# A change to a kernel

A Trainium2 kernel in raw Bass. Each change is traced through the code before it is run; then its result is given, and at the end why.

## The inputs

From the reference program:

~~~python
D_MODEL = 2048
BATCH = 1
SEQ = 256
DEPTH = 1
CHUNK = 64
Q_BLOCK = 128
D_MIX = D_MODEL
M_HEADS = 4
M_DV = D_MIX // 2 // M_HEADS
M_DQK = M_DV // 2
M_QK = 2 * M_HEADS * M_DQK
CONV_W = 4
A_HEADS = 4
A_DV = D_MIX // 2 // A_HEADS
A_DQK = A_DV // 2
D_FF = -(-8 * D_MODEL // (3 * 256)) * 256
RMS_EPS = 1e-6
NEG = -1e30
IN_SIZES = (M_QK, M_HEADS * M_DV, M_HEADS * M_DV, M_HEADS, M_HEADS,
            A_HEADS * 2 * A_DQK, A_HEADS * 2 * A_DQK, A_HEADS * A_DV)
N_IN = sum(IN_SIZES)
kernel_name = 'hymba_mlstm_diffattn_block'
_drawn_inputs = setup_inputs
def setup_inputs(seed: int = 0) -> dict:
    key = jax.random.key(seed)
    ks = jax.random.split(key, 20)
    f32 = jnp.float32
    def nrm(k, shape, scale):
        return jax.random.normal(k, shape, f32) * scale
    return {
        'x': nrm(ks[0], (BATCH, SEQ, D_MODEL), 1.0),
        'norm1_w': 1.0 + nrm(ks[1], (DEPTH, D_MODEL), 0.02),
        'w_in': nrm(ks[2], (DEPTH, D_MODEL, N_IN), D_MODEL ** -0.5),
        'conv_w': nrm(ks[3], (DEPTH, CONV_W, M_QK), CONV_W ** -0.5),
        'conv_b': nrm(ks[4], (DEPTH, M_QK), 0.02),
        'i_bias': nrm(ks[5], (DEPTH, M_HEADS), 0.1),
        'f_bias': jnp.linspace(3.0, 6.0, M_HEADS, dtype=f32)[None, :] + nrm(ks[6], (DEPTH, M_HEADS), 0.1),
        'm_norm_w': 1.0 + nrm(ks[7], (DEPTH, M_HEADS, M_DV), 0.02),
        'q_norm_w': 1.0 + nrm(ks[8], (DEPTH, A_DQK), 0.02),
        'k_norm_w': 1.0 + nrm(ks[9], (DEPTH, A_DQK), 0.02),
        'lambda_q1': nrm(ks[10], (DEPTH, A_DQK), 0.1),
        'lambda_k1': nrm(ks[11], (DEPTH, A_DQK), 0.1),
        'lambda_q2': nrm(ks[12], (DEPTH, A_DQK), 0.1),
        'lambda_k2': nrm(ks[13], (DEPTH, A_DQK), 0.1),
        'a_norm_w': 1.0 + nrm(ks[14], (DEPTH, A_HEADS, A_DV), 0.02),
        'w_out': nrm(ks[15], (DEPTH, D_MIX, D_MODEL), D_MIX ** -0.5),
        'norm2_w': 1.0 + nrm(ks[16], (DEPTH, D_MODEL), 0.02),
        'w_gate': nrm(ks[17], (DEPTH, D_MODEL, D_FF), D_MODEL ** -0.5),
        'w_up': nrm(ks[18], (DEPTH, D_MODEL, D_FF), D_MODEL ** -0.5),
        'w_down': nrm(ks[19], (DEPTH, D_FF, D_MODEL), D_FF ** -0.5),
    }
def setup_inputs(seed=0):
    import zlib
    import numpy as np
    out = dict(_drawn_inputs(seed))
    spreads = {}
    factors = {'conv_b': 8.0,
     'i_bias': 8.0,
     'm_norm_w': 8.0,
     'q_norm_w': 4.743,
     'k_norm_w': 4.469,
     'a_norm_w': 5.546,
     'norm2_w': 4.558}
    for name, (base, spread) in spreads.items():
        noise = np.random.default_rng([zlib.crc32(name.encode()), seed]).standard_normal(out[name].shape)
        drawn = base * np.exp(spread * noise) if base else spread * noise
        out[name] = __import__('jax').numpy.asarray(drawn.astype(out[name].dtype))
    for name, factor in factors.items():
        out[name] = (out[name] * factor).astype(out[name].dtype)
    return out
~~~

## The kernel

This version passes the check below. Parts that the changes do not touch are left out, as marked.

~~~python
import math
from contextlib import ExitStack
import numpy as np
import concourse.bass as bass
from concourse import mybir
F32 = mybir.dt.float32
F32R = mybir.dt.float32r
ALU = mybir.AluOpType
ACT = mybir.ActivationFunctionType
AX = mybir.AxisListType
P = 128
SEQ = 256
TT = SEQ // P
D = 2048
KT = D // P
D_FF = 5632
KF = D_FF // P
NG = 512
CH = 2 * NG
HEADS = 4
DQK = 128
DV = 256
CONV_W = 4
EPS = 1e-6
NEG = -1e30
LAM_INIT = 0.8 - 0.6 * math.exp(-0.3 * 0)
SCALE = DQK ** -0.5
RAW = 4
SPLIT = 4
WARM = 8
C_MQK, C_MV, C_MO, C_IF = 0, 1024, 2048, 3072
C_AQ, C_AK, C_AV = 3080, 4104, 5128
G_AQ, G_AK, G_AV, G_MQ, G_MK, G_MV, G_MO = 0, 2, 4, 6, 7, 8, 10
IN_COLS = [C_AQ + NG * g for g in range(6)] + [NG * g for g in range(6)]
IF_W = 16
GC = KT // 2
IN_CHUNKS = len(IN_COLS) * GC
OUT0 = IN_CHUNKS
OUT_GROUPS = D // NG
FF0 = OUT0 + OUT_GROUPS * GC
FF_SLICES = D_FF // NG
FF_CHUNKS = 2 * GC
DOWN0 = FF0 + FF_SLICES * FF_CHUNKS
CHUNKS = DOWN0 + 2 * KF
R_N1, R_N2, R_MN, R_AN, R_CW, R_CB, R_QN, R_KN, R_LAM = 0, 16, 32, 40, 48, 80, 88, 89, 90
N_PAR = 94
AT_GATES, AT_GATE_TURN, AT_ROWS, AT_COLS = 10, 14, 18, 28
AT_SCORE = [39 + 5 * h for h in range(HEADS)]
AT_PT = [p + 4 for p in AT_SCORE]
AT_PV = [p + 5 for p in AT_SCORE]
AT_Y = [p + 7 for p in AT_SCORE]
AT_CONV = [GC * (G_MQ + 1) + 7, GC * (G_MK + 1) + 7]
AT_MS = [73 + 4 * h for h in range(HEADS)]
AT_MPV = [p + 4 for p in AT_MS]
AT_MY = [94, 99]
LAG = 3
def hybrid_block_kernel(nc, x, x_turned, params, gate_bias, gate_w, weights, out):
    ctx = ExitStack()
    with ctx:
        def sb(name, shape, dt=F32, stack=ctx, parts=P):
            return stack.enter_context(nc.sbuf_tensor(name, [parts] + shape, dt))
        def sem(name):
            return ctx.enter_context(nc.semaphore(name))
        res = sb("res", [TT, D])
# ... lines 65 to 67 left out
        w_hi = sb("w_hi", [SPLIT, CH], F32R)
        w_lo = sb("w_lo", [SPLIT, CH], F32R)
# ... lines 70 to 156 left out
        mix.close()
        ff = ExitStack()
        hid_hi = sb("hid_hi", [KF, SEQ], F32R, ff)
        sb("hid_pad", [1024], F32, ff)
        hid_lo = sb("hid_lo", [KF, SEQ], F32R, ff)
        ff.close()
        acc = [ctx.enter_context(nc.psum_tensor(f"acc{i}", [P, NG], F32)) for i in range(4)]
        aux = [ctx.enter_context(nc.psum_tensor(f"aux{i}", [P, NG], F32)) for i in range(4)]
        first_landed = sem("first_landed")
        first_hi = sem("first_hi")
        first_lo = sem("first_lo")
        warm_ready = sem("warm_ready")
        raw_landed = [sem(f"raw_landed{s}") for s in range(RAW)]
        hi_done = sem("hi_done")
        lo_done = sem("lo_done")
        chunk_used = sem("chunk_used")
        acc_free = sem("acc_free")
        x_landed = [sem(f"x_landed{b}") for b in range(4)]
        xt_landed = [sem(f"xt_landed{b}") for b in range(5)]
        par_landed = sem("par_landed")
        wif_landed = sem("wif_landed")
        bias_landed = sem("bias_landed")
        zeroed = sem("zeroed")
        const_ready = sem("const_ready")
        ident_ready = sem("ident_ready")
        x_hi_done = sem("x_hi_done")
        x_lo_done = sem("x_lo_done")
        gate_sums_ready = sem("gate_sums_ready")
        gates_summed = sem("gates_summed")
        turned = sem("turned")
        scaled_ready = sem("scaled_ready")
        turn_hi = sem("turn_hi")
        turn_lo = sem("turn_lo")
        x_squared = sem("x_squared")
        x_tot = sem("x_tot")
        x_root = sem("x_root")
        r1_ready = sem("r1_ready")
# ... lines 194 to 241 left out
        x1_ready = sem("x1_ready")
        x1_squared = sem("x1_squared")
        x1_tot = sem("x1_tot")
        x1_root = sem("x1_root")
        r2_ready = sem("r2_ready")
        gate_act = sem("gate_act")
        hid_ready = sem("hid_ready")
        hid_turned = sem("hid_turned")
        hid_hi_done = sem("hid_hi_done")
        hid_lo_done = sem("hid_lo_done")
        bank_done = sem("bank_done")
        out_ready = sem("out_ready")
        out_stored = sem("out_stored")
        act_step = sem("act_step")
        dve_step = sem("dve_step")
        w_t = weights.rearrange("c p n -> p c n")
        x_t = x[0].rearrange("(t p) n -> p t n", p=P)
        out_t = out[0].rearrange("(t p) n -> p t n", p=P)
        xt_parts = (slice(0, 2), slice(2, 4), slice(4, 8), slice(8, 12), slice(12, 16))
        block = ctx.enter_context(nc.Block())
        @block.sync
        def _(sp):
            def load(n, slot):
                sp.dma_start(w_raw[:, slot:slot + 1, :], w_t[:, n, :]).then_inc(raw_landed[slot], 16)
            sp.dma_start(xt[:, xt_parts[0], :], x_turned[:, xt_parts[0], :]).then_inc(xt_landed[0], 16)
            sp.dma_start(w_raw[:, 0:1, 0:NG], w_t[:, 0:1, 0:NG]).then_inc(first_landed, 16)
            sp.dma_start(w_raw[:, 0:1, NG:CH], w_t[:, 0:1, NG:CH]).then_inc(raw_landed[0], 16)
            for n in range(1, 8):
                if n < 5:
                    sp.dma_start(xt[:, xt_parts[n], :], x_turned[:, xt_parts[n], :]).then_inc(xt_landed[n], 16)
                if n >= RAW:
                    c = slice(NG * (n - RAW), NG * (n - RAW + 1))
                    sp.dma_start(res[:, :, c], x_t[:, :, c]).then_inc(x_landed[n - RAW], 16)
                    sp.wait_ge(lo_done, n - (RAW - 1))
                load(slice(n, n + 1), n % RAW)
            with sp.Fori(2, CHUNKS // RAW) as i:
                for k in range(RAW):
                    sp.wait_ge(lo_done, i * RAW + (k - (RAW - 1)))
                    load(bass.ds(i * RAW + k, 1), k)
            for j in range(8):
                col, t = NG * (j // 2), j % 2
                sp.wait_ge(out_ready, j + 1)
                sp.dma_start(out_t[:, t, col:col + NG], res[:, t, col:col + NG]).then_inc(out_stored, 16)
            sp.wait_ge(out_stored, 16 * 8)
        @block.gpsimd
        def _(pool):
            pool.memset(ident[:], 0.0).then_inc(zeroed, 1)
            pool.wait_ge(zeroed, 1)
            pool.affine_select(out=ident[:], in_=ident[:], compare_op=ALU.not_equal, fill=1.0, base=0,
                               pattern=[[-1, P]], channel_multiplier=1).then_inc(ident_ready, 1)
            pool.memset(causal[:], 0.0).then_inc(zeroed, 1)
            pool.memset(chunk_mask[:], 0.0).then_inc(zeroed, 1)
            pool.memset(select[:], 0.0).then_inc(zeroed, 1)
            pool.memset(ones[:], 1.0).then_inc(const_ready, 1)
            pool.memset(zero_row[:], 0.0).then_inc(const_ready, 1)
            pool.memset(mv[:, :, :, DV:DV + 1], 1.0).then_inc(const_ready, 1)
            pool.memset(eps, EPS).then_inc(const_ready, 1)
            pool.memset(one_col, 1.0).then_inc(const_ready, 1)
            pool.wait_ge(zeroed, 4)
            pool.affine_select(out=causal[:, 0:P], in_=causal[:, 0:P], compare_op=ALU.is_ge, fill=NEG,
                               base=0, pattern=[[1, P]], channel_multiplier=-1).then_inc(const_ready, 1)
            pool.affine_select(out=chunk_mask[:], in_=chunk_mask[:], compare_op=ALU.is_ge, fill=NEG,
                               base=-64, pattern=[[0, 2], [0, 64]], channel_multiplier=1).then_inc(const_ready, 1)
            pool.affine_select(out=select[:], in_=select[:], compare_op=ALU.not_equal, fill=1.0, base=0,
                               pattern=[[-1, HEADS], [0, P]], channel_multiplier=1).then_inc(const_ready, 1)
            pool.memset(w_if_parts[:, KT * IF_W:].bitcast(F32), 0.0).then_inc(const_ready, 1)
            pool.dma_start(w_if[:], gate_w).then_inc(wif_landed, 16)
            pool.dma_start(bias_if[:], gate_bias).then_inc(bias_landed, 16)
        CONSTS = 9
        parts = (slice(0, P), slice(P, P + SEQ))
        def wif_half(j):
            return w_if_parts[:, 0:KT * IF_W].rearrange("p (k c) -> p k c", k=KT)[:, :, 8 * j:8 * j + 8]
        @block.tensor
        def _(pe):
            def chunk(n, slot, banks, kts, width, hi, lo, first, last, by_bank=False, is_first=False):
                pe.wait_ge(*((first_lo, 1) if is_first else (lo_done, n + 1)))
                for j in range(width):
                    for kk, k in enumerate(kts):
                        if is_first and kk:
                            pe.wait_ge(x_lo_done, 2)
                            pe.wait_ge(lo_done, 1)
                        cols = slice(NG * (kk * width + j), NG * (kk * width + j + 1))
                        for t in range(TT):
                            tok = slice(P * t, P * (t + 1))
                            bank = banks[t][j]
                            pe.matmul(bank[:], hi[:, k, tok], w_lo[:, slot, cols],
                                      start=first and kk == 0, stop=False)
                            pe.matmul(bank[:], lo[:, k, tok], w_hi[:, slot, cols], start=False, stop=False)
                            mm = pe.matmul(bank[:], hi[:, k, tok], w_hi[:, slot, cols], start=False,
                                           stop=last and kk == len(kts) - 1)
                            if by_bank:
                                mm.then_inc(bank_done, 1)
                if not by_bank:
                    mm.then_inc(chunk_used, 1)
            def turn(src, banks, done):
                for t in range(TT):
                    for b in range(4):
                        mm = pe.transpose(banks[t][:, P * b:P * (b + 1)], src[:, t, P * b:P * (b + 1)], ident[:])
                    mm.then_inc(done, 1)
            def gates():
                pe.wait_ge(wif_lo, 1)
                pe.wait_ge(const_ready, CONSTS)
                pe.wait_ge(x_lo_done, KT)
                for k in range(KT):
                    w = w_if_parts[:, IF_W * k:IF_W * k + P]
                    pe.matmul(aux[2][:, 0:SEQ], w, act_hi[:, k, :], start=(k == 0), stop=False)
                    pe.matmul(aux[2][:, 0:SEQ], w, act_lo[:, k, :], start=False, stop=(k == KT - 1))
                pe.matmul(aux[2][:, 288:290], ones[:], lam_prod, start=True, stop=True).then_inc(gates_summed, 1)
            def turn_gates():
                pe.wait_ge(gate_sums_ready, 1)
                for t in range(TT):
                    mm = pe.transpose(aux[2][:, SEQ + IF_W * t:SEQ + IF_W * (t + 1)],
                                      gate_sums[:, P * t:P * (t + 1)], ident[0:IF_W, 0:IF_W])
                mm.then_inc(gates_done, 1)
            def gate_rows():
                pe.wait_ge(gates_read, 1)
                for j in range(2):
                    for t in range(TT):
                        mm = pe.transpose(aux[3][0:HEADS, SEQ * j + P * t:SEQ * j + P * (t + 1)],
                                          gate_cols[:, t, HEADS * j:HEADS * (j + 1)], ident[:])
                mm.then_inc(rows_turned, 1)
            def gate_columns():
                pe.wait_ge(rows_ready, 1)
                pe.wait_ge(lam_read, 1)
                for j, row in enumerate((a_row, neg_m)):
                    for t in range(TT):
                        o = 8 * j + 4 * t
                        mm = pe.transpose(aux[2][:, o:o + 4], row[:, P * t:P * (t + 1)], ident[0:4, 0:4])
                mm.then_inc(cols_turned, 1)
            def scores(h):
                if h == 0:
                    pe.wait_ge(qk_out, 8)
                else:
                    pe.wait_ge(exped, h)
                for c in range(2):
                    b = 2 * h + c
                    pe.matmul(aux[1][:, P * c:P * (c + 1)], aq[:, b, 0:P], ak[:, b, 0:P], start=True, stop=True)
                    mm = pe.matmul(aux[0][:, SEQ * c:SEQ * (c + 1)], aq[:, b, P:SEQ], ak[:, b, :],
                                   start=True, stop=True)
                mm.then_inc(scored, 1)
            def turn_mat(h):
                pe.wait_ge(mat_ready, h + 1)
                if h:
                    pe.wait_ge(mat_out, h)
                for b in range(3):
                    mm = pe.transpose(aux[2][:, P * b:P * (b + 1)], a_mat[:, P * b:P * (b + 1)], ident[:])
                mm.then_inc(mat_turned, 1)
            def attend(h):
                pe.wait_ge(mat_out, h + 1)
                pe.wait_ge(av_ready, 2 * (h // 2 + 1))
                if h:
                    pe.wait_ge(y_mul, h)
                v = slice(DV * h, DV * (h + 1))
                pe.matmul(aux[3][:, 0:DV], a_turn[:, 0:P], av[:, 0, v], start=True, stop=True)
                pe.matmul(aux[3][:, DV:2 * DV], a_turn[:, P:2 * P], av[:, 0, v], start=True, stop=False)
                pe.matmul(aux[3][:, DV:2 * DV], a_turn[:, 2 * P:3 * P], av[:, 1, v],
                          start=False, stop=True).then_inc(pv_done, 1)
            def turn_y(h):
                pe.wait_ge(y_scaled, h + 1)
                for b in range(2):
                    for t in range(TT):
                        mm = pe.transpose(aux[3][:, SEQ * b + P * t:SEQ * b + P * (t + 1)],
                                          stage[:, t, P * b:P * (b + 1)], ident[:])
                mm.then_inc(y_turned, 1)
            def turn_mqk(j):
                pe.wait_ge(stage_ready, 10 + 2 * j)
                if j == 0:
                    pe.wait_ge(exped, HEADS)
                else:
                    pe.wait_ge(conv_done, j)
                for b in range(HEADS):
                    for t in range(TT):
                        o = SEQ * (b % 2) + P * t
                        mm = pe.transpose(aux[b // 2][:, o:o + P], stage[:, t, P * b:P * (b + 1)], ident[:])
                mm.then_inc(m_turned, 1)
            def lstm_scores(h):
                if h == 0:
                    pe.wait_ge(silu_done, 2)
                else:
                    pe.wait_ge(mw_ready, h)
                pe.matmul(aux[0][:, 0:SEQ], mk[:, h, 0:P], mq[:, h, :], start=True, stop=True)
                pe.matmul(aux[0][:, SEQ:SEQ + P], mk[:, h, P:SEQ], mq[:, h, P:SEQ], start=True, stop=True)
                pe.matmul(aux[1][:, 0:SEQ], select[:, h, :], neg_run[:], start=True,
                          stop=True).then_inc(m_scored, 1)
            def lstm_attend(h):
                pe.wait_ge(mw_ready, h + 1)
                pe.wait_ge(mv_ready, 2 * (h // 2 + 1))
                if h == 0:
                    pe.wait_ge(y_mul, HEADS)
                else:
                    pe.wait_ge(mnum_read, 2 * h)
                    pe.wait_ge(msq_done, h)
                pe.matmul(aux[2][:, 0:DV + 1], m_w[:, 0:P], mv[:, 0, h, :], start=True, stop=True)
                pe.matmul(aux[3][:, 0:DV + 1], m_w[:, P:2 * P], mv[:, 0, h, :], start=True, stop=False)
                pe.matmul(aux[3][:, 0:DV + 1], m_w[:, 2 * P:3 * P], mv[:, 1, h, :], start=False,
                          stop=True).then_inc(mpv_done, 1)
# ... lines 438 to 440 left out
            for n in range(IN_CHUNKS):
# ... lines 442 to 444 left out
                if g == 0:
                    pe.wait_ge(x_lo_done, 2 * c + 2 if n else 1)
                banks = acc[2 * (g % 2):2 * (g % 2) + 2]
                chunk(n, n % SPLIT, [[b] for b in banks], (2 * c, 2 * c + 1), 1, act_hi, act_lo,
# ... lines 449 to 481 left out
            for n in range(OUT0, FF0):
                g, c = divmod(n - OUT0, GC)
                if c == 0:
                    if g < 2:
                        pe.wait_ge(acc_free, len(IN_COLS) - 1 + g)
                    else:
                        pe.wait_ge(x1_ready, 2 * (g - 1))
# ... lines 489 to 499 left out
                if g >= 1 and c == LAG:
                    pe.wait_ge(x1_ready, 2 * g)
                    pe.wait_ge(turn_lo, 2 + 2 * g)
                    turn(res[:, :, NG * (g - 1):NG * g], aux[0:2], turned)
            def ff_slice(i, first):
                n = i * FF_CHUNKS + FF0
                for c in range(FF_CHUNKS):
                    if c == 0 and not first:
                        pe.wait_ge(gate_act, i * 2)
                    if c == 0 and first:
                        pe.wait_ge(x1_ready, 6)
                    if c == GC and not first:
                        pe.wait_ge(hid_ready, i * 2)
                    if c == GC and first:
                        pe.wait_ge(x1_ready, 8)
                    if first and c in (0, 2, 4, 6):
                        pe.wait_ge(turn_lo, 6 + c)
                    banks = acc[0:2] if c < GC else acc[2:4]
                    k = 2 * (c % GC)
                    chunk(n + c, c % SPLIT, [[b] for b in banks], (k, k + 1), 1, act_hi, act_lo,
                          c % GC == 0, c % GC == GC - 1)
                    if c == LAG and first:
                        pe.wait_ge(x1_ready, 8)
                        pe.wait_ge(turn_lo, 10)
                        turn(res[:, :, NG * 3:NG * 4], aux[0:2], turned)
                    if c == LAG and not first:
                        turn_hidden(i)
            def turn_hidden(i):
                pe.wait_ge(hid_ready, i * 2)
                pe.wait_ge(hid_lo_done, i * 2 - 2)
                turn(stage, aux[0:2], hid_turned)
            ff_slice(0, True)
            pe.wait_ge(turn_lo, 12)
            with pe.Fori(1, FF_SLICES) as i:
                ff_slice(i, False)
            for p in range(2):
                banks = [[[acc[0], aux[2]], [acc[1], aux[3]]], [[acc[2], aux[0]], [acc[3], aux[1]]]][p]
                for k in range(KF):
                    if p == 0 and k == 0:
# ... lines 539 to 541 left out
                    if p == 0 and k == KF - 4:
                        pe.wait_ge(hid_lo_done, 2 * FF_SLICES)
                    chunk(DOWN0 + p * KF + k, k % SPLIT, banks, (k,), 2, hid_hi, hid_lo,
                          k == 0, k == KF - 1, p == 1 and k == KF - 1)
                    if p == 0 and k == LAG:
                        turn_hidden(FF_SLICES)
        @block.scalar
        def _(act):
            steps = [0]
            def then(ins):
                steps[0] += 1
                ins.then_inc(act_step, 1)
                act.wait_ge(act_step, steps[0])
            def split_hi(n, slot):
                act.wait_ge(raw_landed[slot], 16 * (n // RAW + 1))
                if n >= SPLIT:
                    act.wait_ge(chunk_used, n - (SPLIT - 1))
                act.activation(w_hi[:, slot, :], w_raw[:, slot, :], ACT.Copy).then_inc(hi_done, 1)
            def split_hi_from(start, ahead, c):
                act.wait_ge(raw_landed[c % RAW], ahead * (16 // RAW) + 16 * ((start + c) // RAW + 1))
                act.wait_ge(chunk_used, ahead + (start + c - (SPLIT - 1)))
                act.activation(w_hi[:, c % SPLIT, :], w_raw[:, c % RAW, :], ACT.Copy).then_inc(hi_done, 1)
            def turned_hi(dst, j, t):
                act.wait_ge(scaled_ready, j)
                act.activation(dst, scaled[:, t, :].rearrange("p (k s) -> p k s", k=4),
                               ACT.Copy).then_inc(turn_hi, 1)
            act.dma_start(par[:], params).then_inc(par_landed, 16)
            def x_hi(b):
                act.wait_ge(xt_landed[b], 16)
                for k in range(xt_parts[b].start, xt_parts[b].stop):
                    act.activation(act_hi[:, k, :], xt[:, k, :], ACT.Copy,
                                   scale=par[:, R_N1 + k:R_N1 + k + 1]).then_inc(x_hi_done, 1)
            def x_squares(b):
                act.wait_ge(x_landed[b], 16)
                for t in range(TT):
                    if b:
                        act.wait_ge(x_squared, 2 * b - 1 + t)
                    act.activation(gated[:, t, :], res[:, t, NG * b:NG * (b + 1)], ACT.Square,
                                   accum_out=ss_x[:, t, b:b + 1]).then_inc(x_squared, 1)
            def small_work(n):
                g, c = n // GC, n % GC
                if n < 4:
                    x_hi(n + 1)
                if n in (4, 5, 6, 7):
                    x_squares(n - 4)
                if n == 8:
                    act.wait_ge(x_tot, 1)
                    act.wait_ge(const_ready, CONSTS)
                    act.activation(root, tot, ACT.Sqrt, bias=eps, scale=1.0 / D).then_inc(x_root, 1)
                if n == 9:
                    act.wait_ge(wif_landed, 16)
                    act.activation(wif_half(0), w_if[:], ACT.Copy).then_inc(wif_hi, 1)
                if 1 <= g <= 4 and c == LAG - 1:
                    act.wait_ge(chunk_used, g * GC)
                    banks = acc[2 * ((g - 1) % 2):2 * ((g - 1) % 2) + 2]
                    for t in range(TT):
                        act.activation(gated[:, t, :], banks[t][:], ACT.Square).then_inc(squared, 1)
                if 1 <= g <= 4 and c == LAG:
                    act.wait_ge(qk_var, g)
                    act.activation(qk_root, qk_v, ACT.Sqrt, bias=eps).then_inc(qk_rooted, 1)
                if 1 <= g <= 4 and c == 2 * LAG:
                    dst, w = (aq, R_QN) if g <= 2 else (ak, R_KN)
                    b = 4 * ((g - 1) % 2)
                    for t in range(TT):
# ... lines 606 to 609 left out
                if 5 <= g <= 10 and c == LAG - 1:
                    act.wait_ge(chunk_used, g * GC)
                    banks = acc[2 * ((g - 1) % 2):2 * ((g - 1) % 2) + 2]
                    for t in range(TT):
                        if g - 1 < G_MQ:
                            o = NG * (g - 1 - G_AV)
                            dst, src, done = av[:, t, o:o + NG], banks[t][:], av_ready
                        elif g - 1 < G_MV:
                            dst, src, done = stage[:, t, :], banks[t][:], stage_ready
                            act.wait_ge(y_turned, 3 if g - 1 == G_MQ else 4)
                        else:
                            o = 2 * (g - 1 - G_MV)
                            dst = mv[:, t, o:o + 2, 0:DV]
                            src, done = banks[t][:].rearrange("p (h d) -> p h d", h=2), mv_ready
                        act.activation(dst, src, ACT.Copy, scale=r1[:, t:t + 1]).then_inc(done, 1)
                if n == AT_GATE_TURN + LAG:
# ... lines 626 to 683 left out
                if n in (AT_CONV[0] + 2, AT_CONV[1] + 2):
                    j = int(n > AT_CONV[0] + 2)
                    act.wait_ge(conv_done, j + 1)
                    act.activation((mk if j else mq)[:], conv[:], ACT.Silu).then_inc(silu_done, 1)
                for h in range(HEADS):
                    if n == AT_MS[h] + LAG + 1:
# ... lines 690 to 718 left out
            def x1_squares(g):
                act.wait_ge(x1_ready, 2 * g + 2)
                for t in range(TT):
                    s = act.activation(gated[:, t, :], res[:, t, NG * g:NG * (g + 1)], ACT.Square,
                                       accum_out=ss_x1[:, t, g:g + 1])
                s.then_inc(x1_squared, 1)
            def x1_hi(g):
                for t in range(TT):
                    turned_hi(act_hi[:, 4 * g:4 * g + 4, P * t:P * (t + 1)], 5 + 2 * g + t, t)
            def hidden_hi(i):
                for t in range(TT):
                    act.wait_ge(hid_turned, i * 2 + (t - 1))
                    act.activation(hid_hi[:, bass.ds(i * 4 - 4, 4), P * t:P * (t + 1)],
                                   aux[t][:].rearrange("p (k s) -> p k s", k=4), ACT.Copy).then_inc(hid_hi_done, 1)
            def gate(i, first):
                act.wait_ge(chunk_used, i * FF_CHUNKS + (FF0 + GC))
                if not first:
                    act.wait_ge(hid_ready, i * 2)
                for t in range(TT):
                    act.activation(gated[:, t, :], acc[t][:], ACT.Silu, scale=r2[:, t:t + 1]).then_inc(gate_act, 1)
            act.wait_ge(warm_ready, 1)
            act.activation(gated[:, 0, 0:1], stage[:, 0, 0:1], ACT.Copy)
            act.wait_ge(par_landed, 16)
            act.wait_ge(xt_landed[0], 16)
            for k in range(2):
                act.activation(act_hi[:, k, :], xt[:, k, :], ACT.Copy,
                               scale=par[:, R_N1 + k:R_N1 + k + 1]).then_inc(x_hi_done, 1)
                if k == 0:
                    act.wait_ge(first_landed, 16)
                    act.activation(w_hi[:, 0, 0:NG], w_raw[:, 0, 0:NG], ACT.Copy).then_inc(first_hi, 1)
                else:
                    act.wait_ge(raw_landed[0], 16)
                    act.activation(w_hi[:, 0, NG:CH], w_raw[:, 0, NG:CH], ACT.Copy).then_inc(hi_done, 1)
            for n in range(FF0):
                if n:
# ... lines 754 to 759 left out
            def ff_slice(i, first):
                for c in range(FF_CHUNKS):
# ... lines 762 to 764 left out
                    if c == 2 * LAG and first:
                        x1_hi(3)
                        act.wait_ge(x1_tot, 1)
                        act.activation(root, tot, ACT.Sqrt, bias=eps, scale=1.0 / D).then_inc(x1_root, 1)
                    if c == 2 * LAG and not first:
                        hidden_hi(i)
                    if c == GC + LAG - 1:
                        if first:
                            act.wait_ge(r2_ready, 1)
                        gate(i, first)
            ff_slice(0, True)
            with act.Fori(1, FF_SLICES) as i:
                ff_slice(i, False)
            for c in range(2 * SPLIT):
                split_hi(DOWN0 + c, c % SPLIT)
                if c == 2 * LAG:
                    hidden_hi(FF_SLICES)
            with act.Fori(2, 2 * KF // SPLIT) as i:
                for c in range(SPLIT):
                    split_hi_from(DOWN0, i * SPLIT, c)
        @block.vector
        def _(dve):
            steps = [0]
            def then(*instructions):
                for ins in instructions:
                    steps[0] += 1
                    ins.then_inc(dve_step, 1)
                dve.wait_ge(dve_step, steps[0])
            def split_lo(n, slot):
                dve.wait_ge(hi_done, n + 1)
                dve.tensor_tensor(w_lo[:, slot, :], w_raw[:, slot, :], w_hi[:, slot, :].bitcast(F32),
                                  ALU.subtract).then_inc(lo_done, 1)
            counts = {"turns": 0}
            def weighted(banks, w):
                if counts["turns"]:
                    dve.wait_ge(turn_lo, counts["turns"])
                for t in range(TT):
                    dve.wait_ge(turned, counts["turns"] + t + 1)
                    weights = par[:, w:w + 4].unsqueeze(2).to_broadcast([P, 4, P])
                    dve.tensor_tensor(scaled[:, t, :].rearrange("p (k s) -> p k s", k=4),
                                      banks[t][:].rearrange("p (k s) -> p k s", k=4), weights,
                                      ALU.mult).then_inc(scaled_ready, 1)
            def weighted_lo(hi, lo):
                for t in range(TT):
                    counts["turns"] += 1
                    dve.wait_ge(turn_hi, counts["turns"])
                    tok = slice(P * t, P * (t + 1))
                    dve.tensor_tensor(lo[:, :, tok], scaled[:, t, :].rearrange("p (k s) -> p k s", k=4),
                                      hi[:, :, tok].bitcast(F32), ALU.subtract).then_inc(turn_lo, 1)
            def x_lo(b):
                for k in range(xt_parts[b].start, xt_parts[b].stop):
                    dve.wait_ge(x_hi_done, k + 1)
                    dve.scalar_tensor_tensor(out=act_lo[:, k, :], in0=xt[:, k, :], scalar=par[:, R_N1 + k:R_N1 + k + 1],
                                             in1=act_hi[:, k, :].bitcast(F32), op0=ALU.mult,
                                             op1=ALU.subtract).then_inc(x_lo_done, 1)
            def small_work(n):
                g, c = n // GC, n % GC
                if n < 4:
                    x_lo(n + 1)
                if n == 8:
                    dve.wait_ge(x_squared, 8)
                    dve.tensor_reduce(tot, ss_x, AX.X, ALU.add).then_inc(x_tot, 1)
                    dve.wait_ge(x_root, 1)
                    then(dve.reciprocal(r1, root))
                    dve.scalar_tensor_tensor(out=r1sq, in0=r1, scalar=1.0 / DQK, in1=r1, op0=ALU.mult,
                                             op1=ALU.mult).then_inc(r1_ready, 1)
                if n == 9:
                    dve.wait_ge(wif_hi, 1)
                    dve.tensor_tensor(wif_half(1), w_if[:], wif_half(0).bitcast(F32), ALU.subtract)
                    dve.tensor_tensor(lam_prod, par[:, R_LAM:R_LAM + 2], par[:, R_LAM + 2:R_LAM + 4],
                                      ALU.mult).then_inc(wif_lo, 1)
                if 1 <= g <= 4 and c == LAG - 1:
                    for t in range(TT):
                        dve.wait_ge(squared, 2 * (g - 1) + t + 1)
                        then(dve.tensor_reduce(qk_ss[:, 4 * t:4 * t + 4],
                                               gated[:, t, :].rearrange("p (h d) -> p h d", h=4), AX.X, ALU.add))
                    dve.wait_ge(r1_ready, 1)
                    for t in range(TT):
# ... lines 843 to 845 left out
                if 1 <= g <= 4 and c == LAG + 1:
                    dve.wait_ge(qk_rooted, g)
                    then(dve.reciprocal(qk_f, qk_root))
                    then(dve.tensor_tensor(qk_n, qk_f, qk_f, ALU.mult))
                    then(dve.scalar_tensor_tensor(out=qk_n, in0=qk_v, scalar=EPS, in1=qk_n, op0=ALU.add,
                                                  op1=ALU.mult))
                    then(dve.tensor_scalar(qk_n, qk_n, -0.5, 1.5, ALU.mult, ALU.add))
                    then(*[dve.scalar_tensor_tensor(out=qk_f[:, 4 * t:4 * t + 4], in0=qk_f[:, 4 * t:4 * t + 4],
                                                    scalar=r1[:, t:t + 1], in1=qk_n[:, 4 * t:4 * t + 4],
                                                    op0=ALU.mult, op1=ALU.mult) for t in range(TT)])
                    banks = acc[2 * ((g - 1) % 2):2 * ((g - 1) % 2) + 2]
                    if g >= 2:
                        dve.wait_ge(qk_turned, 2 * (g - 1))
                    for t in range(TT):
                        f = qk_f[:, 4 * t:4 * t + 4].unsqueeze(2).to_broadcast([P, 4, P])
                        dve.tensor_tensor(stage[:, t, :].rearrange("p (h d) -> p h d", h=4),
                                          banks[t][:].rearrange("p (h d) -> p h d", h=4), f,
                                          ALU.mult).then_inc(stage_ready, 1)
                if n == AT_GATES + LAG:
                    dve.wait_ge(gates_summed, 1)
                    dve.tensor_copy(gate_sums[:], aux[2][0:IF_W, 0:SEQ]).then_inc(gate_sums_ready, 1)
                if n == AT_GATE_TURN + LAG:
# ... lines 868 to 871 left out
                    for t in range(TT):
                        s = dve.scalar_tensor_tensor(out=gate_cols[:, t, :], in0=aux[2][:, o[t] + 8:o[t] + 16],
                                                     scalar=r1[:, t:t + 1], in1=gate_part[:, t, :],
                                                     op0=ALU.mult, op1=ALU.add)
                    s.then_inc(gates_read, 1)
                    dve.wait_ge(lam_exped, 1)
                    dve.scalar_tensor_tensor(out=neg_lam, in0=lam_exp[:, 1:2], scalar=-LAM_INIT,
                                             in1=lam_exp[:, 0:1], op0=ALU.add, op1=ALU.subtract
                                             ).then_inc(lam_read, 1)
                if n == AT_ROWS + LAG:
                    dve.wait_ge(rows_turned, 1)
                    dve.wait_ge(bias_landed, 16)
                    then(dve.tensor_scalar(f_pre[:], aux[3][0:HEADS, SEQ:2 * SEQ], bias_if[:, 1:2], None, ALU.add))
                    dve.scalar_tensor_tensor(out=f_abs[:], in0=f_pre[:], scalar=-1.0, in1=f_pre[:],
                                             op0=ALU.mult, op1=ALU.max).then_inc(f_ready, 1)
                    dve.wait_ge(ln_ready, 1)
                    then(dve.scalar_tensor_tensor(out=log_f[:], in0=f_pre[:], scalar=0.0, in1=f_ln[:],
                                                  op0=ALU.min, op1=ALU.subtract))
                    then(dve.tensor_tensor_scan(f_sum[:], log_f[:], zero_row[:], 0.0, ALU.add, ALU.add))
                    then(dve.scalar_tensor_tensor(out=a_row[:], in0=aux[3][0:HEADS, 0:SEQ],
                                                  scalar=bias_if[:, 0:1], in1=f_sum[:], op0=ALU.add,
                                                  op1=ALU.subtract))
                    then(dve.tensor_tensor_scan(m_run[:], a_row[:], a_row[:], NEG, ALU.max, ALU.max))
# ... lines 895 to 900 left out
                for h in range(HEADS):
                    if n == AT_SCORE[h] + LAG:
                        dve.wait_ge(scored, h + 1)
                        t0 = aux[1][:, 0:SEQ].rearrange("p (c k) -> p c k", c=2)
                        t1 = aux[0][:].rearrange("p (c k) -> p c k", c=2)
                        then(dve.tensor_tensor(t0[:, :, 64:P], t0[:, :, 64:P], chunk_mask[:], ALU.add),
                             dve.tensor_tensor(t1[:, :, 192:SEQ], t1[:, :, 192:SEQ], chunk_mask[:], ALU.add))
                        then(dve.tensor_reduce(a_max[:, 0:2], t0, AX.X, ALU.max),
# ... lines 909 to 956 left out
                for h in range(HEADS):
                    if n == AT_MS[h] + LAG:
                        dve.wait_ge(m_scored, h + 1)
                        dve.tensor_tensor(m_arg[:, 0:SEQ], aux[1][:, 0:SEQ], causal[:], ALU.add)
                        dve.tensor_tensor(m_arg[:, SEQ:SEQ + P], aux[1][:, P:SEQ], causal[:, 0:P],
                                          ALU.add).then_inc(m_masked, 1)
                    if n == AT_MS[h] + LAG + 1:
                        dve.wait_ge(m_exped, h + 1)
# ... lines 965 to 1005 left out
            def free_group(n):
                g, c = n // GC, n % GC
                if 1 <= g <= len(IN_COLS) and c == LAG + 2:
                    last = {G_AQ: (stage_ready, 2), G_AQ + 1: (stage_ready, 4), G_AK: (stage_ready, 6),
                            G_AK + 1: (stage_ready, 8), G_AV: (av_ready, 2), G_AV + 1: (av_ready, 4),
                            G_MQ: (stage_ready, 10), G_MK: (stage_ready, 12), G_MV: (mv_ready, 2),
                            G_MV + 1: (mv_ready, 4), G_MO: (sig_done, 2), G_MO + 1: (sig_done, 4)}[g - 1]
                    dve.wait_ge(*last)
                    dve.sem_inc(acc_free, 1)
            def x1_group(g):
                dve.wait_ge(chunk_used, OUT0 + (g + 1) * GC)
                for t in range(TT):
                    r = res[:, t, NG * g:NG * (g + 1)]
                    dve.tensor_tensor(r, r, acc[2 * (g % 2) + t][:], ALU.add).then_inc(x1_ready, 1)
            def x1_block(g):
                weighted(aux[0:2], R_N2 + 4 * g)
                weighted_lo(act_hi[:, 4 * g:4 * g + 4, :], act_lo[:, 4 * g:4 * g + 4, :])
            def hidden(i):
                dve.wait_ge(chunk_used, i * FF_CHUNKS + FF0)
                dve.wait_ge(gate_act, i * 2)
                for t in range(TT):
                    dve.scalar_tensor_tensor(out=stage[:, t, :], in0=acc[2 + t][:], scalar=r2[:, t:t + 1],
                                             in1=gated[:, t, :], op0=ALU.mult, op1=ALU.mult).then_inc(hid_ready, 1)
            def hidden_lo(i):
                for t in range(TT):
                    dve.wait_ge(hid_hi_done, i * 2 + (t - 1))
                    ks, tok = bass.ds(i * 4 - 4, 4), slice(P * t, P * (t + 1))
                    dve.tensor_tensor(hid_lo[:, ks, tok], aux[t][:].rearrange("p (k s) -> p k s", k=4),
                                      hid_hi[:, ks, tok].bitcast(F32), ALU.subtract).then_inc(hid_lo_done, 1)
            for n in range(FF0):
                if n == 0:
                    dve.memset(stage[:, 0, 0:SEQ], 0.0).then_inc(warm_ready, 1)
                    dve.wait_ge(par_landed, 16)
                    for k in range(2):
                        dve.wait_ge(x_hi_done, k + 1)
                        dve.scalar_tensor_tensor(out=act_lo[:, k, :], in0=xt[:, k, :],
                                                 scalar=par[:, R_N1 + k:R_N1 + k + 1],
                                                 in1=act_hi[:, k, :].bitcast(F32), op0=ALU.mult,
                                                 op1=ALU.subtract).then_inc(x_lo_done, 1)
                        half = slice(NG * k, NG * (k + 1))
                        dve.wait_ge(*((first_hi, 1) if k == 0 else (hi_done, 1)))
                        dve.tensor_tensor(w_lo[:, 0, half], w_raw[:, 0, half], w_hi[:, 0, half].bitcast(F32),
                                          ALU.subtract).then_inc(first_lo if k == 0 else lo_done, 1)
                else:
                    split_lo(n, n % SPLIT)
                small_work(n)
# ... lines 1052 to 1056 left out
            def ff_slice(i, first):
                for c in range(FF_CHUNKS):
                    split_lo(i * FF_CHUNKS + (FF0 + c), c % SPLIT)
                    if first and c == LAG - 1:
                        x1_group(3)
                    if first and c == 2 * LAG:
                        x1_block(3)
                        dve.wait_ge(x1_squared, 4)
                        dve.tensor_reduce(tot, ss_x1, AX.X, ALU.add).then_inc(x1_tot, 1)
                        dve.wait_ge(x1_root, 1)
                        dve.reciprocal(r2, root).then_inc(r2_ready, 1)
                        dve.wait_ge(r2_ready, 1)
                    if not first and c == LAG - 1:
                        hidden(i)
                    if not first and c == 2 * LAG:
                        hidden_lo(i)
            ff_slice(0, True)
            with dve.Fori(1, FF_SLICES) as i:
                ff_slice(i, False)
            def output(p):
                banks = [[acc[0], acc[1], aux[2], aux[3]], [acc[2], acc[3], aux[0], aux[1]]][p]
                for j in range(4):
                    if p:
                        dve.wait_ge(bank_done, j + 1)
                    else:
                        dve.wait_ge(chunk_used, DOWN0 + KF)
                    col, t = CH * p + NG * (j // 2), j % 2
                    r = res[:, t, col:col + NG]
                    dve.tensor_tensor(r, r, banks[j][:], ALU.add).then_inc(out_ready, 1)
            for c in range(2 * SPLIT):
                split_lo(DOWN0 + c, c % SPLIT)
                if c == LAG - 1:
                    hidden(FF_SLICES)
                if c == 2 * LAG:
                    hidden_lo(FF_SLICES)
            with dve.Fori(2, KF // SPLIT) as i:
                for c in range(SPLIT):
                    split_lo(i * SPLIT + (DOWN0 + c), c)
            for c in range(SPLIT):
                split_lo(DOWN0 + KF + c, c)
                if c == LAG - 1:
# ... lines 1098 to 1101 left out
            output(1)
def _chunks(w, cols, k0=0):
    groups = [np.roll(w[:, c:c + NG].reshape(GC, 2, P, NG), -(k0 // 2), axis=0) for c in cols]
    return np.stack(groups).transpose(0, 1, 3, 2, 4).reshape(-1, P, CH)
def kernel(**inputs):
    import concourse.bacc as bacc
# ... lines 1108 to 1125 left out
    }
    nc = bacc.Bacc("TRN2", target_bir_lowering=False, num_devices=1)
    arrays, args = {}, []
    for name, v in data.items():
        v = np.ascontiguousarray(v)
        arrays[f"in_{name}"] = v
        args.append(nc.dram_tensor(f"in_{name}", v.shape, mybir.dt.from_np(v.dtype), kind="ExternalInput").ap())
    args.append(nc.dram_tensor("out_0", (1, SEQ, D), F32, kind="ExternalOutput").ap())
    hybrid_block_kernel(nc, *args)
    r = run_bass_kernel_spmd(nc, [arrays], core_ids=[0])
    return r.results[0]["out_0"]
~~~

## The check

Each version is built for the chip and then run in the instruction-level simulator with its race detector on. The run must end, and the outputs must be finite and agree with the reference within bounds. A version can fail by a data race, a semaphore race, a deadlock, NaN or inf, wrong values, a read of memory that it has not written, or a refusal by the build. The simulator fills memory that was never written with NaN and refuses most reads of bytes that still belong to an earlier tile.

## Change 1, to the kernel above

~~~diff
--- before.py
+++ after.py
@@ -172,7 +172,7 @@
         chunk_used = sem("chunk_used")
         acc_free = sem("acc_free")
         x_landed = [sem(f"x_landed{b}") for b in range(4)]
-        xt_landed = [sem(f"xt_landed{b}") for b in range(5)]
+        xt_landed = [sem(f"xt_landed{b}") for b in range(6)]
         par_landed = sem("par_landed")
         wif_landed = sem("wif_landed")
         bias_landed = sem("bias_landed")
@@ -257,7 +257,7 @@
         w_t = weights.rearrange("c p n -> p c n")
         x_t = x[0].rearrange("(t p) n -> p t n", p=P)
         out_t = out[0].rearrange("(t p) n -> p t n", p=P)
-        xt_parts = (slice(0, 2), slice(2, 4), slice(4, 8), slice(8, 12), slice(12, 16))
+        xt_parts = [slice(k, k + 2) for k in range(0, 8, 2)] + [slice(8, 12), slice(12, 16)]
         block = ctx.enter_context(nc.Block())
         @block.sync
         def _(sp):
@@ -267,7 +267,7 @@
             sp.dma_start(w_raw[:, 0:1, 0:NG], w_t[:, 0:1, 0:NG]).then_inc(first_landed, 16)
             sp.dma_start(w_raw[:, 0:1, NG:CH], w_t[:, 0:1, NG:CH]).then_inc(raw_landed[0], 16)
             for n in range(1, 8):
-                if n < 5:
+                if n < 6:
                     sp.dma_start(xt[:, xt_parts[n], :], x_turned[:, xt_parts[n], :]).then_inc(xt_landed[n], 16)
                 if n >= RAW:
                     c = slice(NG * (n - RAW), NG * (n - RAW + 1))
@@ -278,11 +278,12 @@
                 for k in range(RAW):
                     sp.wait_ge(lo_done, i * RAW + (k - (RAW - 1)))
                     load(bass.ds(i * RAW + k, 1), k)
-            for j in range(8):
-                col, t = NG * (j // 2), j % 2
+            stores = [(j % 2, NG * (j // 2), NG) for j in range(7)]
+            stores += [(1, D - NG, NG // 2), (1, D - NG // 2, NG // 2)]
+            for j, (t, col, width) in enumerate(stores):
                 sp.wait_ge(out_ready, j + 1)
-                sp.dma_start(out_t[:, t, col:col + NG], res[:, t, col:col + NG]).then_inc(out_stored, 16)
-            sp.wait_ge(out_stored, 16 * 8)
+                sp.dma_start(out_t[:, t, col:col + width], res[:, t, col:col + width]).then_inc(out_stored, 16)
+            sp.wait_ge(out_stored, 16 * len(stores))
         @block.gpsimd
         def _(pool):
             pool.memset(ident[:], 0.0).then_inc(zeroed, 1)
@@ -305,6 +306,7 @@
             pool.affine_select(out=select[:], in_=select[:], compare_op=ALU.not_equal, fill=1.0, base=0,
                                pattern=[[-1, HEADS], [0, P]], channel_multiplier=1).then_inc(const_ready, 1)
             pool.memset(w_if_parts[:, KT * IF_W:].bitcast(F32), 0.0).then_inc(const_ready, 1)
+            pool.wait_ge(xt_landed[3], 16)
             pool.dma_start(w_if[:], gate_w).then_inc(wif_landed, 16)
             pool.dma_start(bias_if[:], gate_bias).then_inc(bias_landed, 16)
         CONSTS = 9
@@ -313,6 +315,14 @@
             return w_if_parts[:, 0:KT * IF_W].rearrange("p (k c) -> p k c", k=KT)[:, :, 8 * j:8 * j + 8]
         @block.tensor
         def _(pe):
+            def last_tile(bank, k, tok, hi, lo, slot, cols):
+                for h in range(2):
+                    part = slice(NG // 2 * h, NG // 2 * (h + 1))
+                    c = slice(cols.start + part.start, cols.start + part.stop)
+                    pe.matmul(bank[:, part], hi[:, k, tok], w_lo[:, slot, c], start=False, stop=False)
+                    pe.matmul(bank[:, part], lo[:, k, tok], w_hi[:, slot, c], start=False, stop=False)
+                    pe.matmul(bank[:, part], hi[:, k, tok], w_hi[:, slot, c], start=False,
+                              stop=h == 1).then_inc(bank_done, 1)
             def chunk(n, slot, banks, kts, width, hi, lo, first, last, by_bank=False, is_first=False):
                 pe.wait_ge(*((first_lo, 1) if is_first else (lo_done, n + 1)))
                 for j in range(width):
@@ -324,12 +334,15 @@
                         for t in range(TT):
                             tok = slice(P * t, P * (t + 1))
                             bank = banks[t][j]
+                            if by_bank and j == width - 1 and t == TT - 1:
+                                last_tile(bank, k, tok, hi, lo, slot, cols)
+                                continue
                             pe.matmul(bank[:], hi[:, k, tok], w_lo[:, slot, cols],
                                       start=first and kk == 0, stop=False)
                             pe.matmul(bank[:], lo[:, k, tok], w_hi[:, slot, cols], start=False, stop=False)
                             mm = pe.matmul(bank[:], hi[:, k, tok], w_hi[:, slot, cols], start=False,
                                            stop=last and kk == len(kts) - 1)
-                            if by_bank:
+                            if by_bank and not (j == width - 1 and t == TT - 1):
                                 mm.then_inc(bank_done, 1)
                 if not by_bank:
                     mm.then_inc(chunk_used, 1)
@@ -580,7 +593,7 @@
                                    accum_out=ss_x[:, t, b:b + 1]).then_inc(x_squared, 1)
             def small_work(n):
                 g, c = n // GC, n % GC
-                if n < 4:
+                if n < 5:
                     x_hi(n + 1)
                 if n in (4, 5, 6, 7):
                     x_squares(n - 4)
@@ -819,7 +832,7 @@
                                              op1=ALU.subtract).then_inc(x_lo_done, 1)
             def small_work(n):
                 g, c = n // GC, n % GC
-                if n < 4:
+                if n < 5:
                     x_lo(n + 1)
                 if n == 8:
                     dve.wait_ge(x_squared, 8)
@@ -1076,6 +1089,13 @@
             def output(p):
                 banks = [[acc[0], acc[1], aux[2], aux[3]], [acc[2], acc[3], aux[0], aux[1]]][p]
                 for j in range(4):
+                    if p and j == 3:
+                        for h in range(2):
+                            part = slice(NG // 2 * h, NG // 2 * (h + 1))
+                            r = res[:, 1, D - NG + part.start:D - NG + part.stop]
+                            dve.wait_ge(bank_done, 4 + h)
+                            dve.tensor_tensor(r, r, banks[3][:, part], ALU.add).then_inc(out_ready, 1)
+                        return
                     if p:
                         dve.wait_ge(bank_done, j + 1)
                     else:
~~~

### Trace

1. Hunks in order.
   - `xt_landed` grows from 5 to 6 semaphores.
   - `xt_parts` becomes 0:2, 2:4, 4:6, 6:8, 8:12, 12:16.
   - The SP loop loads parts 1 to 5.
   - The stores become nine: seven 512 columns wide and two 256 wide, with `out_stored` waited at 144.
   - Pool waits on `xt_landed[3]` before its two DMAs.
   - `last_tile` is new on PE. It splits the last bank's matmuls into two column halves and increments `bank_done` after each half.
   - `chunk` diverts its last tile to `last_tile` and skips the old increment there.
   - `x_hi` and `x_lo` run for n < 5.
   - `output(1)` adds the last bank in two halves, each incrementing `out_ready`.

2. Coverage of `xt`. The list comprehension gives four slices, 0:2 to 6:8, and two more follow, so k runs 0 to 15 with no gap. Part 0 keeps its explicit load, and `n < 6` issues parts 1 to 5 on semaphores 1 to 5, each incremented once by 16. `x_hi(n + 1)` for n = 0 to 4 consumes parts 1 to 5. DVE waits `x_hi_done, k + 1`, which counts k and not parts, so the new sizes leave it exact.

3. Does PE still get its activations in time? After part 0 `x_lo_done` is 2. After `small_work(0)` to `small_work(4)` it is 4, 6, 8, 12, 16. Chunk n of group 0 waits `2 * c + 2`: chunk 1 wants 4, chunk 2 wants 6, chunk 3 wants 8, chunk 4 wants 10 and chunk 7 wants 16. Chunk 2's value now arrives exactly at trip 1 and chunk 3's at trip 2, each no later than the chunk's own weight split.

4. Could the later part 5 close a cycle?
   - SP issues part 5 at n = 5, after the n = 4 `wait_ge(lo_done, 1)`. That increment comes from DVE's first trip, which needs only parts and chunks already issued.
   - ACT at n = 4 runs `split_hi(4)`, which needs `raw_landed[0]` at 32 and `chunk_used` at 1. `load(4)` sits behind `lo_done` 1, and chunk 0 needs `x_lo_done` 2.
   - `x_hi(5)` then waits `xt_landed[5]`, issued before SP's wait on `lo_done` 2. That value belongs to trip 1, before trip 4.
   - DVE's `x_lo(5)` follows `split_lo(4)`, and chunk 4 needs only 10.

   No cycle forms. The loop lines around `small_work` are partly left out. The printed waits all resolve.

5. Might anything overwrite `xt` before the delayed read? The layout of `xt` is among the omitted lines. The printed ACT write in the same window is `x_squares(0)` into `gated`, unordered against `x_lo` both in the old trip and in the new one, so the change opens no new pair there. By n = 8, `x_tot` is posted by DVE after all its `x_lo` work. PE's `gates` waits `x_lo_done, KT`.

6. Pool's new wait. `xt_landed[3]` is issued at SP's n = 3, and SP has no wait before n = 4. Every `const_ready` and `ident_ready` increment precedes the wait in Pool's code. The users, `wif_landed` at ACT n = 9 and `bias_landed` at DVE n = 21, are later and feed nothing that SP's early trips need. It only delays two small loads.

7. Store counts. `output(0)` gives `out_ready` 1 to 4 for columns 0 and 512. `output(1)` gives 5, 6, 7 for (t0, 1024), (t1, 1024), (t0, 1536), then 8 and 9 for t1 columns 1536:1792 and 1792:2048. The list `stores` holds entries 4, 5, 6 with the same coordinates, then (1, 1536, 256) and (1, 1792, 256). SP waits 1 to 9 in that order. The nine DMAs add 144, and only the full total is waited on.

8. `last_tile` arithmetic. The call is at p = 1, k = 43, width 2, one kt. j = 0 gives `bank_done` 1 (`acc[2]`) and 2 (`acc[3]`). j = 1, t = 0 gives 3 (`aux[0]`). j = 1, t = 1 enters `last_tile` on `aux[1]`, with cols 512:1024 cut at 768, and gives 4 and 5. `start=False` is right, because the k = 0 chunk set the bits over all 512 columns. `continue` leaves `mm` unused, since `by_bank` skips `chunk_used`. The three products per half match the old sum. Values and counts agree.

9. Who touches `aux[1]` between `bank_done` 4 and 5? DVE does `dve.wait_ge(bank_done, 4 + h)` and for h = 0 runs `dve.tensor_tensor(r, r, banks[3][:, part], ALU.add)` with part 0:256. `banks[3]` is `aux[1]`. PE, right after the matmul that posted 4, issues three more into `bank[:, 256:512]`, and `bank` is the same `aux[1]`. No wait sits between the halves on PE, and nothing holds DVE until 5. The addresses are disjoint, so the question is whether the bank matters.

10. `aux{i}` is `[P, NG]` F32: 512 × 4 = 2048 bytes, one whole bank over all four quadrants. The Trainium skill's PSUM page states that a TensorE write and a VectorE read in the same bank × quadrant at one time raise a collision even at disjoint columns, with wrong data for the reader, and asks for guarding by bank. The two halves share bank and quadrants. The old code had one `bank_done` per bank, posted after its last write, so DVE entered a bank only when PE had left it.

11. Might timing keep them apart? DVE starts `aux[0]`'s 512-column add when 3 is posted, while PE runs six half matmuls. The VectorE page's fp32 `tensor_tensor` cost for 512 columns is about 691 ns. Six warm 256-column streams at one column per cycle come to about 650 ns, if F32R runs at that rate, which the Trainium skill does not say. The margin is thin, and no semaphore makes it an order. Elsewhere PE waits by whole bank: `gate_columns` waits `lam_read` before it writes columns 0 to 15 of `aux[2]`, a bank whose lambda sums sit at 288:290.

12. Weighing. The input-side hunks and the counts close. The open fault is the DVE read of `aux[1][:, 0:256]` after `bank_done` 4 against PE's writes to `aux[1][:, 256:512]`, unordered within one bank. It lies at the very end of the run, and nothing earlier fails. A detector that compares only byte ranges, or only overlap in time, could miss it. The forecast is a data race of the PSUM bank kind.

Verdict before the run: it fails with a data race (chance of passing: 27 in 100).

### Result

The version failed with a data race.

~~~text
PsumBankConflict: PSUM bank conflict (core 0): DVE READ(aux1) and the earlier PE WRITE(aux1) both use PSUM bank 5, partitions 0-31, and nothing orders them: the earlier instruction is PE instruction #5022 and engine DVE is only synchronized with PE instructions through #5019.
Prior Instruction I-3811 :  PE Matmult out=[dt.float32@aux1_set+256:[[512, 128], [1, 256]]] in=[dt.float32r@w_hi_set+3840:[[4096, 128], [1, 256]], dt.float32r@hid_hi_set+11136:[[11264, 128], [1, 128]]] start_tensor_calc=False stop_tensor_calc=True tile_size=(128, 128) tile_position=(0, 0)  update:S[bank_done]++1
Current Instruction I-5700 : DVE TensorTensor wait:S[bank_done]>=4 out=[dt.float32@res_set+3584:[[4096, 128], [1, 256]]] in=[dt.float32@res_set+3584:[[4096, 128], [1, 256]], dt.float32@aux1_set:[[512, 128], [1, 256]]] op=AluOpType.add  update:S[out_ready]++1
~~~

## Trying a fix

Step 9, with step 10, found it. DVE TensorTensor, held by `bank_done`>=4, is ordered after PE only through #5019. PE's #5022, three matmuls later, writes `aux1` from column 256. Waiting for 5 clears the bank and keeps both split adds and stores.

~~~diff
--- before.py
+++ after.py
@@ -1094,5 +1094,5 @@
                             part = slice(NG // 2 * h, NG // 2 * (h + 1))
                             r = res[:, 1, D - NG + part.start:D - NG + part.stop]
-                            dve.wait_ge(bank_done, 4 + h)
+                            dve.wait_ge(bank_done, 5)
                             dve.tensor_tensor(r, r, banks[3][:, part], ALU.add).then_inc(out_ready, 1)
                         return
~~~

Both reads of `aux1` now follow PE's last write. The fifth increment is certain, and it does not depend on anything DVE does in `output(1)`, so no cycle arises. The nine `out_ready` increments and the nine stores keep their counts. The remaining risk is a hidden fault: only the second half's final matmul carries `stop=True`, and the earlier conflict may have hidden an objection to reading the first half. Copying the old input order on fewer parts adds little risk. Chance of passing: 88 in 100.

The patched version passed the check.

The run confirms that waiting for `bank_done` 5 removes the conflict and that reading the first half, whose own final matmul has `stop=False`, passes after the second half's final matmul with `stop=True`; the patched version was not run on a chip. It cures the fault and keeps the split adds and nine stores, but gives up the first add's overlap with the second half's matmuls. The forecast's "Copying the old input order on fewer parts" is false: the patch copies nothing, and `xt_parts` has six parts, up from five.

## Why change 1 failed

The Trainium skill's PSUM page gives the rule that decides the case: accesses by PE and DVE to one bank × quadrant must be ordered, even at disjoint columns. Before the change, the last bank's single `bank_done` increment sat on its final matmul, so `wait_ge(bank_done, j + 1)` ordered DVE's add after every PE write there.

A chip would be harmed if the accesses overlap, as nothing prevents: the page reports `PSUM_COLLISION` and wrong data for the reader.

The trace in hindsight. Steps 9 and 10 decided it, and they hold. The counts of steps 7 and 8 hold when redone: nine stores making 144, and `bank_done` 4 and 5 from the halves.

The result settles step 12's doubt: this detector checks banks and ordering, beyond byte ranges or overlap in time. Step 11's timing, whose F32R rate was a stated guess, did not matter to it.

The patched version leaves the new `xt` parts and Pool's wait in place, and passed with them. Steps 4 and 5 touched left-out lines and said so.

To carry over. When a PSUM tile's completion signal is split by columns so that VectorE can start early, check whether TensorE still writes the same bank and quadrants after the first signal; disjoint columns do not order the two engines.
